# A change to a kernel

A Trainium2 kernel in raw Bass. Each change is traced through the code before it is run; then its result is given, and at the end why.

## The inputs

From the reference program:

~~~python
D_MODEL = 1024
BATCH = 1
SEQ = 256
DEPTH = 2
HEAD_DIM = 64
HGRN_WIDTH = D_MODEL // 4
HGRN_HEADS = HGRN_WIDTH // HEAD_DIM
HGRN_KEY_DIM = HEAD_DIM
HGRN_VAL_DIM = HEAD_DIM
HGRN_KEY_WIDTH = HGRN_HEADS * HGRN_KEY_DIM
HGRN_CHUNK = 64
ATTN_WIDTH = 3 * D_MODEL // 8
ATTN_HEADS = ATTN_WIDTH // HEAD_DIM
DILATED_PAIRS = ((128, 1), (512, 4), (2048, 16))
ATTN_BLOCK = 128
NUM_BUCKETS = 32
MAX_DISTANCE = 2048
SSM_WIDTH = D_MODEL - HGRN_WIDTH - ATTN_WIDTH
SSM_HEADS = SSM_WIDTH // HEAD_DIM
SSM_GROUPS = 2
SSM_STATE = 128
SSM_CONV = 4
SSM_CHUNK = 64
SSM_CONV_CH = SSM_WIDTH + 2 * SSM_GROUPS * SSM_STATE
MIX_WIDTH = HGRN_WIDTH + ATTN_WIDTH + SSM_WIDTH
IN_SIZES = (HGRN_KEY_WIDTH, HGRN_KEY_WIDTH, HGRN_WIDTH, HGRN_WIDTH, ATTN_WIDTH, ATTN_WIDTH, ATTN_WIDTH, SSM_WIDTH, SSM_CONV_CH, SSM_HEADS)
IN_COLS = 2 * HGRN_KEY_WIDTH + 2 * HGRN_WIDTH + 3 * ATTN_WIDTH + SSM_WIDTH + SSM_CONV_CH + SSM_HEADS
PEER_HEADS = 8
PEER_NKEYS = 128
PEER_DKEY = 128
def setup_inputs(seed=0):
    out = dict(first_inputs(seed))
    for name, value in second_inputs(seed + 1).items():
        if name != "x":
            out[name + "_2"] = value
    return out
def setup_inputs(seed=0):
    import zlib
    import numpy as np
    out = dict(_drawn_inputs(seed))
    spreads = {}
    factors = {'hgrn_norm_w': 6.446,
     'q_norm_w': 8.0,
     'k_norm_w': 8.0,
     'rel_bias': 3.554,
     'ssm_d': 5.503,
     'ssm_norm_w': 3.073,
     'ffn_norm_w': 8.0,
     'peer_w_query': 2.682,
     'peer_sub_keys': 2.692,
     'peer_down': 2.978,
     'peer_up': 2.681,
     'norm_mix_2': 4.598,
     'norm_ffn_2': 2.954,
     'norm_final_2': 8.21,
     'rg_conv_b_2': 3.059,
     'rg_b_a_2': 29.031,
     'rg_b_x_2': 22.028,
     'nsa_b_gate_2': 64.0,
     'nsa_pe_k_2': 64.0,
     'nsa_pe_v_2': 64.0}
    for name, (base, spread) in spreads.items():
        noise = np.random.default_rng([zlib.crc32(name.encode()), seed]).standard_normal(out[name].shape)
        drawn = base * np.exp(spread * noise) if base else spread * noise
        out[name] = jnp.asarray(drawn.astype(out[name].dtype))
    for name, factor in factors.items():
        out[name] = (out[name] * factor).astype(out[name].dtype)
    return out
~~~

## The kernel

This version passes the check below. Parts that the changes do not touch are left out, as marked.

~~~python
from contextlib import ExitStack
import numpy as np
import concourse.bass as bass
from concourse import mybir
F32 = mybir.dt.float32
U32 = mybir.dt.uint32
U8 = mybir.dt.uint8
ALU = mybir.AluOpType
ACT = mybir.ActivationFunctionType
AX = mybir.AxisListType
P = 128
T = 256
TT = T // P
D = 1024
KD = D // P
DEPTH = 2
HD = 64
SLOT = KD * 512
SLOTS = 3
EPS = 1e-6
U_I, U_G, U_Q, U_K, U_V, U_Z = 0, 256, 512, 896, 1280, 1664
IN_ORDER = (0, 5, 6, 1, 2, 3, 4)
AH = 6
SH = 6
SG = 2
PH = 8
TOPK = 16
NKEYS = 128
HYBRID_BLOCKS = 11
NSA_BLOCKS = 9
RG_BLOCKS_N = 7
STEPS_MLP = 32
RING = 4
NEG = -1.0e30
NUM_BUCKETS = 32
MAX_DISTANCE = 2048
NH = 16
NG = 4
NC = 15
ROWS = 64 * 3 + 384 + 6
COLS = 8 + 8 + 28 + 7 + 1
DT_TOK = 152
GT0, GT1, GT2 = 192, 160, 152
HALF = NKEYS // 2
GROUP = 4
GROUPS = DT_TOK // GROUP
TILES0, TILES1, TILES2 = 64, 32, 8
TILES = TILES0 + TILES1 + TILES2
GBUF = 4
CUT = tuple(HALF + 3 + 31 * n // 20 for n in range(GROUPS))
LATE_TILES = range(HALF, NKEYS, 2)
ROUTE_ORDER = (1, 0)
ROUTE_TILES = (1, 1, 1, 1, 2, 2)
EARLY_PAIR_AT = (28, 31, 35, 39, 41, 43, 46, 49, 59, 62)
EXP_AT = (15, 54)
WIDE, NARROW = 4, 4
CANDS = WIDE * TOPK + (TOPK - WIDE) * NARROW
CHOICE_AT = 62
# ... lines 59 to 64 stand in the diff
    return SLOT_ORDER[section][b % SLOTS]
def loads_until(section, b):
# ... lines 67 to 72 stand in the diff
    return (i + 2 * layer) % RING
def gated_before(s):
    return GROUP * sum(c < s for c in CUT)
def parts(s):
    g = gated_before(s)
    return (g > 0) + (g < DT_TOK)
def kept(s):
    return 2 + sum(parts(i) for i in range(s + 1)) + sum(c < s - 1 for c in CUT)
def put_by(s):
    return kept(s) + (s - 1 in CUT)
class Chain:
    def __init__(self, eng, sem):
        self.eng, self.sem, self.n = eng, sem, 0
    def add(self, ins):
        self.n += 1
        ins.then_inc(self.sem, 1)
    def sync(self):
        self.eng.wait_ge(self.sem, self.n)
    def link(self, ins):
        self.add(ins)
        self.sync()
def program(nc, I, out):
    ctx = ExitStack()
    with ctx:
        def sb(n, s, d=F32):
            return ctx.enter_context(nc.sbuf_tensor(n, s, d))
        ring = sb("weight_ring", [P, SLOTS * SLOT])
        X = sb("residual", [P, TT, D])
        HT = sb("hidden_T", [P, KD, T])
        arena = sb("arena", [P, 32768])
        ident = sb("identity", [P, P])
        hmask = sb("level_masks", [P, 8, P], U8)
        causal = sb("causal_T", [P, P])
        anti = sb("anti_identity", [P, P])
        iota = sb("iota_row", [P, P])
        pcols = sb("column_params", [P, DEPTH, COLS])
        prows = sb("row_params", [P, DEPTH, ROWS])
        pdts = sb("dt_params", [SH, DEPTH, 4])
        rcol = sb("rg_params", [P, 80])
        lball = sb("lower_bounds", [P, DEPTH, 2])
        lbs = sb("lower_bound_now", [P, DEPTH, 2, 2])
        subks = sb("sub_keys_T", [P, DEPTH, NKEYS])
        stat = sb("statistics", [P, 256])
        zrow = sb("zeros", [P, T])
        fold = sb("fold_parts", [P, 64 + 32 + 32])
        pick8 = sb("pick_eight", [P, P])
        pack = sb("choice_pack", [P, 2, P])
        picked = sb("choice_by_pair", [P, 2, TILES])
        adot = sb("pair_dots", [P, 8])
        cpair = sb("pair_weights", [P, 8])
        bank = [ctx.enter_context(nc.psum_tensor(f"bank{i}", [P, 512], F32)) for i in range(8)]
        class Places:
            def __init__(self, at=0):
                self.at = at
            def __call__(self, *dims):
                n = int(np.prod(dims))
                v = arena[:, self.at:self.at + n]
                self.at += n
                assert self.at <= 32768, self.at
                if len(dims) == 1:
                    return v
                names = "abcde"[:len(dims)]
                return v.rearrange(f"p ({' '.join(names)}) -> p {' '.join(names)}",
                                   **{c: s for c, s in zip(names[1:], dims[1:])})
        at = Places()
        QC = at(512)
        U = at(TT, 2048)
        XC = at(7, T)
        DT = at(T)
        MIX = at(TT, D)
        TOEP = at(AH, T)
        QK, SQ = at(TT, 12, HD), at(TT, 12, HD)
        QKT = at(6, T)
        PR = at(AH, 384)
        PT = at(AH, 3, P)
        SHARED_AT = at.at
        GE, LC, reset, BC = at(512), at(512), at(512), at(512)
        EX_AT = at.at
        EX = at(8, 512)
        KEY_AT = at.at
        KEY = at(512)
        QL, KL = at(2, 512), at(2, 512)
        AD_AT = at.at
        AD = at(TT, 4, P)
        AX01 = at(4, P)
        OH, OS, GS = at(TT, 4, HD), at(TT, 4, HD), at(TT, 4, HD)
        sel = at(SH, P)
        at2 = Places(SHARED_AT)
        ones, dtv, cum, tmp1, tmp2, tmp3, tmp4 = (at2(T) for _ in range(7))
        assert at2.at <= EX_AT
        at2 = Places(EX_AT)
        XV, XA = at2(7, T), at2(7, T)
        assert at2.at <= KEY_AT
        at2 = Places(EX_AT)
        YS, YQ = at2(TT, 384), at2(TT, 384)
        assert at2.at <= EX_AT + 7 * T
# ... lines 169 to 171 left out
        assert at2.at <= AD_AT
# ... lines 173 to 177 left out
        XN = at4(TT, D)
        JUNK = at4(TT, D)
        HACT = arena[:, 0:NKEYS * DT_TOK].rearrange("p (n t) -> p n t", t=DT_TOK)
# ... lines 181 to 187 left out
        early_scores = at4(16, NKEYS)
        assert at4.at <= NKEYS * DT_TOK
        at4 = Places(NKEYS * DT_TOK)
        PAIR = at4(GBUF, 2 * D)
        ACC, GX = at4(3, D), at4(2, D)
        at4 = Places(NKEYS * DT_TOK)
        S1 = (early_scores, at4(16, NKEYS))
        EQ = (CAND[:, 1, :, :].rearrange("p h (i j) -> p h i j", j=16), S1[1].rearrange("p (h i) n -> p h (i n)", h=PH)
              .rearrange("p h (i j) -> p h i j", j=16))
        at4 = Places(NKEYS * DT_TOK + 2 * 2 * D)
        QT = at4(PH, T)
        at5 = Places(2 * TT * D)
        YG, RG_Y, XR, RG_R, RG_I, RG_T, RG_V, RG_A = (at5(KD, T) for _ in range(8))
        rt = at5(8, 8)
        at6 = Places(2 * TT * D)
# ... lines 203 to 211 left out
        OA = at6(TT, D)
# ... lines 213 to 215 left out
        assert at5.at <= 24576 and at6.at <= 24576
# ... lines 217 to 222 left out
        nrow = at6(48 + D)
        scratch = ring[:, 2 * SLOT:3 * SLOT]
# ... lines 225 to 245 left out
        stream_names = "step_loaded0 step_loaded1 step_loaded2 step_loaded3 step_used hidden_ready stream_added dve_chain".split()
        peer_names = (
            "gate_bent gate_exp_ready choice_ready choice_turned choice_T "
            "onehots_equal onehots_ready gates_product hidden_kept gated late_gated routing_done pack_ready "
# ... lines 250 to 252 left out
        late_names = (
            "rg_gates rg_gate_act rg_half rg_tanh rg_root_in rg_root rg_state "
            "cmp_hidden cmp_bias cmp_biased cmp_act cmp_out cmp_copied nsa_scores nsa_biased nsa_negmax nsa_probs "
            "nsa_turned nsa_PT nsa_product nsa_copied nsa_gates nsa_loaded final_out"
        ).split()
        names = front_names + stream_names + peer_names + mlp_names + late_names
        S = {n: ctx.enter_context(nc.semaphore(n)) for n in names}
        block_loaded = [ctx.enter_context(nc.semaphore(f"block_loaded{i}")) for i in range(SLOTS)]
        cols_loaded = ctx.enter_context(nc.semaphore("cols_loaded"))
        params_loaded = ctx.enter_context(nc.semaphore("params_loaded"))
        zeros_ready = ctx.enter_context(nc.semaphore("zeros_ready"))
        first_loaded = ctx.enter_context(nc.semaphore("first_loaded"))
        const_loaded = ctx.enter_context(nc.semaphore("const_loaded"))
        bias_product = ctx.enter_context(nc.semaphore("bias_product"))
        masks_ready = ctx.enter_context(nc.semaphore("masks_ready"))
        bounds_exp = ctx.enter_context(nc.semaphore("bounds_exp"))
        bounds_done = ctx.enter_context(nc.semaphore("bounds_done"))
        bias_ready = ctx.enter_context(nc.semaphore("bias_ready"))
        bias_stored = ctx.enter_context(nc.semaphore("bias_stored"))
        section_done = ctx.enter_context(nc.semaphore("section_done"))
        section_open = ctx.enter_context(nc.semaphore("section_open"))
        section_passed = ctx.enter_context(nc.semaphore("section_passed"))
        pack_moved = ctx.enter_context(nc.semaphore("pack_moved"))
        pair_loaded = [ctx.enter_context(nc.semaphore(f"pair_loaded{i}")) for i in range(GBUF)]
        out_stored = ctx.enter_context(nc.semaphore("out_stored"))
        toep_dram = nc.dram_tensor("distance_bias_scratch", (AH, 384), F32, kind="Internal").ap()
        block = ctx.enter_context(nc.Block())
        def section_end(eng, n):
            eng.drain().then_inc(section_done, 1)
            eng.wait_ge(section_open, n + 1)
            eng.sem_inc(section_passed, 1)
        @block.sync
        def _(sp):
            def block(n, b, load):
                s = slot_of(n, b)
                sp.dma_start(ring[:, s * SLOT:(s + 1) * SLOT], load(b)).then_inc(block_loaded[s], 16)
            def dense(n, load, loaded=SLOTS):
                for b in range(loaded, SECTION_BLOCKS[n]):
                    if b >= SLOTS:
                        sp.wait_ge(S["proj_done"], 2 * (b - SLOTS + 1) + 2 * (b == HYBRID_BLOCKS - 1))
                    block(n, b, load)
            def clear(group):
                for name in group:
                    sp.sem_clear(S[name])
            def mixer_loads():
                sp.dma_start(TOEP, bass.AP(tensor=toep_dram.tensor, offset=0, ap=[[1, P], [384, AH], [1, T]])).then_inc(
                    S["toeplitz_loaded"], 16)
                sp.dma_start(sel[0:SH, :, :], I["c_sel"]).then_inc(S["sel_loaded"], 16)
            def stream(n, steps, load, ahead=None):
                sp.wait_ge(S["proj_done"], 2 * SECTION_BLOCKS[n])
                for r in range(RING):
                    sp.dma_start(ring[:, r * 2048:(r + 1) * 2048], load(r)).then_inc(S[f"step_loaded{r}"], 16)
                if ahead:
                    sp.wait_ge(S["hidden_ready"], 1)
                    sp.wait_ge(S["hidden_act"], 1)
                    sp.wait_ge(S["hidden_gated"], 1)
                    clear(front_names)
                with sp.Fori(1, steps // RING) as it:
                    for r in range(RING):
                        sp.wait_ge(S["step_used"], it * RING + (r - RING + 1))
                        sp.dma_start(ring[:, r * 2048:(r + 1) * 2048], load(it * RING + r)).then_inc(
                            S[f"step_loaded{r}"], 16)
                if ahead:
# ... lines 316 to 343 stand in the diff
                sp.sem_inc(section_passed, 1)
                clear(group)
                sp.drain().then_inc(section_open, 1)
            hybrid_block = [lambda b: I["dense_h"][0, b], lambda b: I["dense_h"][1, b]]
            sp.dma_start(X[:], I["x"].rearrange("b (t p) d -> p (b t) d", p=P)).then_inc(first_loaded, 16)
            sp.dma_start(ident[:], I["c_ident"]).then_inc(first_loaded, 16)
            block(0, 0, hybrid_block[0])
            for dst, name in ((lball, "lower_bounds_in"), (arena[:, 30300:31324].rearrange("p (l t) -> p l t", t=P), "c_masks"),
                              (causal, "c_causal"), (anti, "c_anti"), (iota, "c_iota")):
                sp.dma_start(dst[:], I[name]).then_inc(const_loaded, 16)
            sp.dma_start(arena[0:NUM_BUCKETS + 1, 31600:31600 + AH], I["rel_bias_aug"]).then_inc(const_loaded, 16)
            sp.dma_start(arena[0:NUM_BUCKETS + 1, 31700:31700 + 384], I["c_bucket"]).then_inc(const_loaded, 16)
            block(0, 1, hybrid_block[0])
            block(0, 2, hybrid_block[0])
            sp.wait_ge(bias_ready, 1)
            sp.dma_start(toep_dram, arena[0:AH, 32200:32200 + 384]).then_inc(bias_stored, 16)
            sp.wait_ge(bias_stored, 16)
            rg_block = lambda b: I["dense_rg"][b]
# ... lines 362 to 372 stand in the diff
                src = I[name].partition_broadcast(P) if name == "rows_nsa" else I[name]
                sp.dma_start(dst, src).then_inc(S["nsa_loaded"], 16)
            dense(2, rg_block)
            stream(2, STEPS_MLP, lambda i: I["mlp"][0, i], nsa_block)
            section_clear(2, stream_names + mlp_names)
            dense(3, nsa_block)
            stream(3, STEPS_MLP, lambda i: I["mlp"][1, i])
            y = out["y"].rearrange("b (t p) d -> p (b t) d", p=P)
            for tt in range(TT):
                sp.wait_ge(S["final_out"], tt + 1)
                sp.dma_start(y[:, tt, :], XN[:, tt, :]).then_inc(out_stored, 16)
            sp.wait_ge(out_stored, 16 * TT)
        @block.tensor
        def _(pe):
            mm = nc.tensor.matmul
            section = [0]
            def turn(o, i, n=P):
                return nc.tensor.transpose(o, i, ident[0:n, 0:n])
            def norm(count):
                for _ in range(16):
                    mm(bank[1][:, 0:P], ident[:], ident[:], start=True, stop=True)
                for tt in range(TT):
                    pe.wait_ge(S["norm_scaled"], count * TT + tt + 1)
                    for kq in range(2):
                        for k in range(4):
                            last = turn(bank[tt * 2 + kq][:, k * P:(k + 1) * P],
                                        XN[:, tt, (kq * 4 + k) * P:(kq * 4 + k + 1) * P])
                        last.then_inc(S["norm_turned"], 1)
            def turn_rows(src, turned):
                for tt in range(TT):
                    for kq in range(2):
                        for k in range(4):
                            last = turn(bank[tt * 2 + kq][:, k * P:(k + 1) * P],
                                        src[:, tt, (kq * 4 + k) * P:(kq * 4 + k + 1) * P])
                        last.then_inc(turned, 1)
            def blk(b):
                s = slot_of(section[0], b)
                pe.wait_ge(block_loaded[s], 16 * loads_until(section[0], b))
                if b >= 2:
                    pe.wait_ge(S["proj_out_act"], b - 1)
                    pe.wait_ge(S["proj_out_dve"], b - 1)
                return ring[:, s * SLOT:(s + 1) * SLOT].rearrange("p (k n) -> p k n", k=KD)
            def rows(b, src, n=512, between={}):
                w = blk(b)
                for tt in range(TT):
                    for k in range(KD):
                        last = mm(bank[4 + 2 * (b % 2) + tt][:, 0:n], src[:, k, tt * P:(tt + 1) * P], w[:, k, 0:n],
                                  start=k == 0, stop=k == KD - 1)
                        if k < KD - 1 and (tt, k) in between:
                            between[tt, k]()
                    last.then_inc(S["proj_done"], 1)
            def out_rows(first):
                w = [blk(first), blk(first + 1)]
                for tt in range(TT):
                    for c in range(2):
                        for k in range(KD):
                            last = mm(bank[4 + 2 * ((first + c) % 2) + tt][:], HT[:, k, tt * P:(tt + 1) * P], w[c][:, k, :],
                                      start=k == 0, stop=k == KD - 1)
                        last.then_inc(S["proj_done"], 1)
            def out_halves(first, src, ready):
                w = [blk(first), blk(first + 1)]
                for k0 in (0, KD // 2):
# ... lines 435 to 453 left out
            def stream(steps):
                outs = [bank[4 + o] for o in range(4)]
                def up(i, r):
                    pe.wait_ge(S[f"step_loaded{r}"], i * (16 // RING) + 16 if isinstance(i, int) else i * 4 + 16)
                    for k in range(KD):
                        last = mm(bank[r % 2][:, 0:T], ring[:, r * 2048 + k * P:r * 2048 + (k + 1) * P], HT[:, k, :],
                                  start=k == 0, stop=k == KD - 1)
                    last.then_inc(S["hidden_ready"], 1)
                def down(i, r, first=False, final=False):
                    pe.wait_ge(S["hidden_gated"], i + (r + 1))
                    for o in range(4):
                        last = mm(outs[o][:], act_c[:, r, (o // 2) * P:(o // 2 + 1) * P],
                                  ring[:, r * 2048 + 1024 + (o % 2) * 512:r * 2048 + 1024 + (o % 2 + 1) * 512],
                                  start=first, stop=final)
                        if final or o == 3:
                            last.then_inc(S["step_used"], 1)
                up(0, 0)
                up(0, 1)
                for r in range(RING):
                    down(0, r, first=r == 0)
                    up(RING if r + 2 >= RING else 0, (r + 2) % RING)
                with pe.Fori(1, steps // RING - 1) as it:
                    for r in range(RING):
                        down(it * RING, r)
                        up(it * RING + (RING if r + 2 >= RING else 0), (r + 2) % RING)
                i = steps - RING
                for r in range(RING):
                    down(i, r, final=r == RING - 1)
                    if r + 2 < RING:
                        up(i, r + 2)
            pe.wait_ge(first_loaded, 32)
            def hybrid(l):
# ... lines 486 to 601 left out
                columns(2, tiles=3, small=SH, between={(1, 3): lambda: level(1), (2, 0): lambda: level(2), (2, 3): lambda: level(3),
                                                       (2, 6): lambda: level(4), (3, 2): lambda: level(5), (3, 5): lambda: level(6)})
                rows(3, HT, between={(0, 0): lambda: level(7), (0, 3): lambda: level(8)})
                rows(4, HT, between={(0, 1): hgrn_product, (0, 4): ssm_groups, (1, 6): ssm_small})
                rows(5, HT, between={(0, 4): ssm_rows})
                rows(6, HT, between={(0, 2): ssm_product, (1, 2): qk_turn})
                for h in range(4):
                    att_scores(h)
                att_turn(0)
                att_scores(4)
                att_turn(1)
                att_values(0)
                att_scores(5)
                for h in range(2, AH):
                    att_turn(h)
                    att_values(h - 1)
                att_values(AH - 1)
                pe.wait_ge(S["mix_part"], 4)
                turn_rows(MIX, S["mix_turned"])
                pe.wait_ge(S["mix_T"], 4)
                out_rows(7)
                norm(1)
                pe.wait_ge(S["norm_hidden"], 8)
                columns(9)
                columns(10)
                pe.wait_ge(S["proj_out_act"], 11)
                pe.wait_ge(S["proj_out_dve"], 11)
                pe.wait_ge(params_loaded, 80)
                for tt in ROUTE_ORDER:
                    for h in range(PH):
                        for c in range(2):
                            last = mm(bank[tt * 4 + h // 4 * 2 + c][:, (h % 4) * P:(h % 4 + 1) * P],
                                      QT[64 * c:64 * c + 64, h, tt * P:(tt + 1) * P], subk[64 * c:64 * c + 64, :],
                                      start=True, stop=True)
                            if h % 4 == 3:
                                last.then_inc(S["key_scores"], 1)
                pe.wait_ge(S["hidden_kept"], 2)
                for k in range(KD):
                    for rep in range(2):
                        mm(bank[4 + k // 4][64 * rep:64 * rep + 64, (k % 4) * P:(k % 4 + 1) * P], HT[:, k, GT0:T], ident[:],
                           start=True, stop=True)
                    for rep in range(4):
                        last = mm(bank[6 + k // 4][32 * rep:32 * rep + 32, (k % 4) * P:(k % 4 + 1) * P], HT[:, k, GT1:GT0], ident[:],
                                  start=True, stop=True)
                last.then_inc(S["pair_rows"], 1)
                peer(l)
            def peer(l):
                def hidden(s):
                    i, r = s // 2, buffer_of(l, s // 2)
                    pe.wait_ge(S[f"step_loaded{r}"], 16 * (i // RING + 1))
                    pe.wait_ge(S["hidden_kept"], kept(s - 3) if s >= 3 else 2)
                    w = ring[:, r * 2048 + (s % 2) * 1024:r * 2048 + (s % 2 + 1) * 1024]
                    for k in range(KD):
                        last = mm(bank[s % 3][:, 0:DT_TOK], w[:, k * P:(k + 1) * P], HT[:, k, 0:DT_TOK],
                                  start=k == 0, stop=k == KD - 1)
                    last.then_inc(S["hidden_ready"], 1)
                def gates(n):
                    pe.wait_ge(S["onehots_ready"], GROUP * (n + 1))
                    if n >= 5:
                        pe.wait_ge(S["gated"], n - 4)
                    for j in range(GROUP):
                        last = mm(bank[3 + n % 5][:, j * P:(j + 1) * P], OH1[:, n % 3, j, :], OH2[:, n % 3, j, :],
# ... lines 664 to 677 stand in the diff
                    hidden(s)
                pe.wait_ge(S["choice_ready"], 6)
                for w, src in enumerate((N1, N2, TS)):
                    turn(bank[3 + w][:, 0:P], src[:, 0, :, :].rearrange("p a b -> p (a b)"))
                    turn(bank[3 + w][:, P:DT_TOK], src[0:DT_TOK - P, 1, :, :].rearrange("p a b -> p (a b)"),
                         DT_TOK - P).then_inc(S["choice_turned"], 1)
                for s in range(CHOICE_AT, HALF):
                    hidden(s)
                for s in range(HALF, NKEYS):
                    hidden(s)
                    for n in range(GROUPS):
                        if CUT[n] == s:
                            gates(n)
                pe.wait_ge(S["gated"], GROUPS)
                pe.wait_ge(S["hidden_kept"], kept(CUT[-1] + 2))
                for s in range(NKEYS):
                    if s > CUT[0]:
                        pe.wait_ge(S["late_gated"], s - CUT[0])
                    back(s)
                    if s == LATE_ROWS_AT:
                        for k in range(KD):
                            last = mm(bank[2 + k // 4][0:TILES2, (k % 4) * P:(k % 4 + 1) * P], HT[:, k, GT2:GT1], ident[:],
                                      start=True, stop=True)
                        last.then_inc(S["pair_rows"], 1)
                    if s == LATE_ROWS_AT + 24:
                        pe.wait_ge(S["pair_rows"], 8)
# ... lines 704 to 710 stand in the diff
                    mm(bank[2 + q][GT0 - P:P, :], fold[:, 0:64], ACC[:, 0, q * 512:(q + 1) * 512], start=True, stop=True)
                    mm(bank[2 + q][GT1 - P:GT0 - P, :], fold[:, 64:96], ACC[:, 1, q * 512:(q + 1) * 512], start=True, stop=True)
                    mm(bank[2 + q][0:GT1 - P, :], fold[:, 96:128], ACC[:, 2, q * 512:(q + 1) * 512], start=True, stop=True)
                pe.wait_ge(S["down_copied"], 4)
                for k in range(KD):
                    last = turn(bank[k // 4][:, (k % 4) * P:(k % 4 + 1) * P], OT[:, k, 0:P])
                last.then_inc(S["back_turned"], 1)
                for k in range(KD):
                    last = turn(bank[2 + k // 4][0:DT_TOK - P, (k % 4) * P:(k % 4 + 1) * P], OT[:, k, P:DT_TOK])
                last.then_inc(S["back_turned"], 1)
            for l in range(DEPTH):
                section[0] = l
                hybrid(l)
                section_end(pe, l)
            section[0] = DEPTH
            norm(0)
            pe.wait_ge(S["norm_hidden"], 4)
            for b in range(3):
                columns(b)
            w = blk(3)
            for n in range(4):
                pe.wait_ge(S["conv_done"], n + 1)
                for j in range(2):
                    c = 2 * n + j
                    if c >= 4:
                        pe.wait_ge(S["rg_gate_act"], 2 * (c - 3))
                    for g in range(2):
                        for k in range(2):
                            last = mm(bank[c % 4][:, g * T:(g + 1) * T],
                                      w[:, 2 * n + k, g * 256 + j * P:g * 256 + (j + 1) * P], XR[:, 2 * n + k, :],
                                      start=k == 0, stop=k == 1)
                    last.then_inc(S["rg_gates"], 1)
            pe.wait_ge(S["rg_gates"], KD)
            pe.sem_inc(S["proj_done"], 2)
            columns(4)
            out_halves(5, RG_Y, S["rg_state"])
            norm(1)
            pe.wait_ge(S["norm_hidden"], 8)
            stream(STEPS_MLP)
            section_end(pe, DEPTH)
            section[0] = DEPTH + 1
            norm(0)
            pe.wait_ge(S["norm_hidden"], 4)
            for b in range(3):
                columns(b)
            for b in (3, 4):
                w = blk(b)
                for tt in range(TT):
                    for k in range(KD):
                        mm(bank[b - 3][:, tt * 256:(tt + 1) * 256], HT[:, k, tt * P:(tt + 1) * P], w[:, k, 256:512],
                           start=k == 0, stop=k == KD - 1)
                for g in range(NG):
                    for half in range(2):
                        for k in range(KD):
                            last = mm(bank[4 + 2 * (b % 2) + g // 2][64 * half:64 * half + 64, (g % 2) * T:(g % 2 + 1) * T],
                                      w[:, k, g * HD:(g + 1) * HD], HT[:, k, :], start=k == 0, stop=k == KD - 1)
                    if g % 2:
                        last.then_inc(S["proj_done"], 1)
            rows(5, HT, 48)
            blk(6)
            w1 = ring[:, 0:SLOT].rearrange("p (w r n) -> p w r n", w=2, r=32)
            pe.wait_ge(S["nsa_loaded"], 16 * 6)
# ... lines 773 to 848 left out
        def _(pool):
            for l in range(DEPTH):
# ... lines 851 to 855 left out
                for j in range(TILES):
# ... lines 857 to 868 left out
                    pool.indirect_dma_start(PAIR[:, j % GBUF, :], None, I["expert_rows"],
# ... lines 870 to 872 left out
            section_end(pool, DEPTH)
        @block.scalar
        def _(act):
# ... lines 876 to 889 left out
            act.dma_start(pcols[:], I["cols_h"].rearrange("l p c -> p l c")).then_inc(cols_loaded, 16)
            for l in range(DEPTH):
                act.dma_start(prows[:, l, :], I["rows_h"][l].partition_broadcast(P)).then_inc(params_loaded, 16)
            act.dma_start(pdts[:, :, 0:2], I["dts_h"].rearrange("l h c -> h l c")).then_inc(params_loaded, 16)
            act.dma_start(subks[:], I["subk_h"].rearrange("l p n -> p l n")).then_inc(params_loaded, 16)
            act.dma_start(rcol[:], I["cols_rg"]).then_inc(params_loaded, 16)
            act.wait_ge(first_loaded, 32)
            def hybrid(l):
# ... lines 898 to 974 left out
                def hidden(s):
                    g = gated_before(s)
                    act.wait_ge(S["hidden_ready"], s + 1)
                    if g:
                        if s - 3 > CUT[0]:
                            act.wait_ge(S["late_gated"], s - 3 - CUT[0])
# ... lines 981 to 983 left out
                def gates_ahead(n):
                    act.wait_ge(S["gated"], n + 1)
                    A(HACT[:, CUT[n] + 1:NKEYS, GROUP * n:GROUP * (n + 1)],
                      bank[3 + n % 5][:].rearrange("p (t n) -> p n t", t=GROUP)[:, CUT[n] + 1:NKEYS, :], ACT.Copy).then_inc(
# ... lines 988 to 1014 left out
                for s in range(HALF, NKEYS):
                    hidden(s)
                    for n in range(GROUPS):
                        if CUT[n] == s - 1:
# ... lines 1019 to 1021 left out
                    for n in range(3, GROUPS):
                        if CUT[n - 3] + 2 == s:
# ... lines 1024 to 1042 left out
            def stream_act(steps, func):
                with act.Fori(0, steps // RING) as it:
                    for r in range(RING):
                        act.wait_ge(S["hidden_ready"], it * RING + (r + 1))
                        A(act_g[:, r % 2, :], bank[r % 2][:, 0:T], func).then_inc(S["hidden_act"], 1)
            for l in range(DEPTH):
# ... lines 1049 to 1076 left out
            section_end(act, DEPTH)
# ... lines 1078 to 1118 left out
        def _(dve):
# ... lines 1120 to 1124 left out
            def norm_rows(count, tt, weights=None):
                dve.wait_ge(S["norm_squares"], TT * count + tt + 1)
                V.tensor_scalar(SST[:, 2 + tt:3 + tt], SST[:, tt:tt + 1], 1.0 / D, EPS, ALU.mult, ALU.add).then_inc(S["norm_mean"], 1)
# ... lines 1128 to 1174 left out
            def hybrid(l):
# ... lines 1176 to 1179 left out
                if l == 0:
# ... lines 1181 to 1187 left out
                    V.tensor_tensor(lball[:], lball[:], bc(lo.unsqueeze(1), [P, DEPTH, 2]), ALU.subtract).then_inc(bounds_done, 1)
# ... lines 1189 to 1420 left out
                def dot(j):
# ... lines 1422 to 1425 left out
                    rows = PAIR[:, j % GBUF, 0:D]
                    V.tensor_tensor_reduce(out=rows, in0=rows, in1=GX[:, group_of(j) % 2, :], scale=1.0, scalar=0.0, op0=ALU.mult, op1=ALU.add,
                                           accum_out=adot[:, j % 6:j % 6 + 1]).then_inc(S["pair_dot"], 1)
                def weigh(j):
                    dve.wait_ge(S["pair_weight"], j + 1)
                    rows, c = PAIR[:, j % GBUF, D:2 * D], cpair[:, j % 6:j % 6 + 1]
                    acc = ACC[:, group_of(j), :]
                    if j in (0, TILES0, TILES0 + TILES1):
                        V.tensor_scalar(acc, rows, c, None, ALU.mult).then_inc(S["pair_added"], 1)
                    else:
                        dve.wait_ge(S["pair_added"], j)
                        V.scalar_tensor_tensor(acc, rows, c, acc, ALU.mult, ALU.add).then_inc(S["pair_added"], 1)
# ... lines 1438 to 1529 left out
                link(V.scalar_tensor_tensor(pack[:, 1, :], N1[:, 1, :, :].rearrange("p a b -> p (a b)"), float(NKEYS),
# ... lines 1531 to 1549 left out
                def keep(n):
                    c = CUT[n] + 1
                    dve.wait_ge(S["gates_product"], n + 1)
                    dve.wait_ge(S["hidden_kept"], kept(CUT[n]))
                    h = HACT[:, 0:c, GROUP * n:GROUP * (n + 1)]
                    V.tensor_tensor(h, h, bank[3 + n % 5][:].rearrange("p (t n) -> p n t", t=GROUP)[:, 0:c, :], ALU.mult).then_inc(
                        S["gated"], 1)
                def late(s):
                    g = gated_before(s)
                    dve.wait_ge(S["hidden_kept"], put_by(s))
                    V.tensor_tensor(HACT[:, s, 0:g], LATE[:, s % 3, 0:g], HACT[:, s, 0:g], ALU.mult).then_inc(S["late_gated"], 1)
# ... lines 1561 to 1565 left out
                for s in range(HALF, NKEYS):
                    if s > CUT[0]:
                        late(s)
                    for n in range(GROUPS):
                        if CUT[n] == s:
                            keep(n)
                            if n + 3 < GROUPS:
# ... lines 1573 to 1586 left out
            def stream_dve(steps, gated):
                with dve.Fori(0, steps // RING) as it:
                    for r in range(RING):
                        dve.wait_ge(S["hidden_act"], it * RING + (r + 1))
                        g = act_g[:, r % 2, :]
                        V.tensor_tensor(act_c[:, r, :], g, WT[:, bass.ds(it * RING + r, 1), :].rearrange("p a b -> p (a b)") if gated else g,
                                        ALU.mult).then_inc(S["hidden_gated"], 1)
                for o in range(4):
                    dve.wait_ge(S["step_used"], steps + o)
# ... lines 1596 to 1598 left out
            for l in range(DEPTH):
# ... lines 1600 to 1660 left out
            section_end(dve, DEPTH)
# ... lines 1662 to 1740 left out
            norm_added(7, ncol[:, 8:16])
            stream_dve(STEPS_MLP, False)
            for tt in range(TT):
                norm_rows(2, tt, nrow[:, 48:48 + D])
def t5_bucket(dist):
    exact = NUM_BUCKETS // 2
    d = np.maximum(dist, 1).astype(np.float32)
    large = exact + (np.log(d / exact) / np.log(MAX_DISTANCE / exact) * (NUM_BUCKETS - exact)).astype(np.int32)
    return np.where(dist < exact, dist, np.minimum(large, NUM_BUCKETS - 1)).astype(np.int32)
def constants():
    c = {}
    c["c_ident"] = np.eye(P, dtype=np.float32)
    c["c_anti"] = np.ascontiguousarray(np.eye(P, dtype=np.float32)[::-1])
    c["c_iota"] = np.tile(np.arange(P, dtype=np.float32), (P, 1))
    s, t = np.arange(P)[:, None], np.arange(P)[None, :]
    c["c_causal"] = (t >= s).astype(np.float32)
    masks = np.zeros((P, 8, P), np.float32)
    masks[:, 0] = s == t
    for lv in range(1, 8):
        b = 1 << (lv - 1)
        masks[:, lv] = (s // (2 * b) == t // (2 * b)) & ((s // b) % 2 == 0) & ((t // b) % 2 == 1)
    c["c_masks"] = masks
    sel = np.zeros((SH, SH, P), np.float32)
    for h in range(SH):
        sel[h, h] = 1.0
    c["c_sel"] = sel
    dist = T - 1 - np.arange(384)
    ok = np.maximum(dist, 0)
    times = sum(((ok % dil == 0) & (ok <= 128 * dil)).astype(int) for dil in (1, 4, 16))
    times = np.where(dist >= 0, times, 0)
    onehot = np.zeros((NUM_BUCKETS + 1, 384), np.float32)
    seen = times > 0
    onehot[t5_bucket(ok)[seen], np.arange(384)[seen]] = 1.0
    onehot[NUM_BUCKETS] = np.where(seen, np.log(np.maximum(times, 1)), NEG).astype(np.float32)
    c["c_bucket"] = onehot
    i = np.arange(P)[:, None]
    key, late, end = i - np.arange(P), P + i - np.arange(T), np.arange(NC) * 16 + 31
    d = np.concatenate([key, late, i - end, key, late, P + i - end], 1)
    c["c_distance"] = np.where(d >= 0, d, -NEG).astype(np.float32)
    c["c_valid"] = np.stack([np.arange(P) >= 31, np.ones(P, bool)], 1).astype(np.float32)
    return c
def blocks_of(w, n=512):
    rows, cols = w.shape
    pad = -cols % n
    if pad:
        w = np.concatenate([w, np.zeros((rows, pad), w.dtype)], 1)
    v = w.reshape(KD, P, (cols + pad) // n, n).transpose(2, 1, 0, 3)
    return v.reshape(-1, P, KD * n)
def by_column(v):
    return v.reshape(-1, P).T
def layouts(a):
    m = dict(constants())
    m["x"] = a["x"]
    m["rel_bias_aug"] = np.concatenate([a["rel_bias"], np.ones((1, AH), np.float32)])
    m["lower_bounds_in"] = a["hgrn_lower_bounds"].reshape(DEPTH, 2, P).transpose(2, 0, 1)
    m["dense_h"] = np.stack([np.concatenate([blocks_of(a["w_in"][l])[list(IN_ORDER)], blocks_of(a["w_out"][l]), blocks_of(a["peer_w_query"][l])])
                             for l in range(DEPTH)])
    m["cols_h"] = np.stack([np.concatenate([
        by_column(a["attn_norm_w"][l]), by_column(a["ffn_norm_w"][l]),
        a["ssm_conv_w"][l].reshape(4, 7, P).transpose(2, 1, 0).reshape(P, 28), by_column(a["ssm_conv_b"][l]),
        np.full((P, 1), l * NKEYS * NKEYS, np.float32)], 1) for l in range(DEPTH)])
    m["rows_h"] = np.concatenate([a["hgrn_norm_w"], a["q_norm_w"], a["k_norm_w"], a["ssm_norm_w"], a["ssm_d"]], 1)
    m["dts_h"] = np.stack([a["ssm_dt_bias"], a["ssm_a_log"]], 2)
# ... lines 1804 to 1811 stand in the diff
    m["dense_rg"] = np.concatenate([rg_in[2:4], rg_in[0:1], blocks_of(gates), rg_in[1:2], blocks_of(a["rg_w_out_2"][0])])
    m["cols_rg"] = np.concatenate([
        by_column(a["norm_mix_2"][0]), by_column(a["norm_ffn_2"][0]),
        a["rg_conv_w_2"][0].reshape(4, KD, P).transpose(2, 1, 0).reshape(P, 32), by_column(a["rg_conv_b_2"][0]),
        by_column(a["rg_b_a_2"][0]), by_column(a["rg_b_x_2"][0]), by_column(a["rg_lambda_2"][0])], 1)
    w1 = np.stack([a["nsa_w1_k_2"][0], a["nsa_w1_v_2"][0]]).reshape(2, 32, HD, HD).transpose(2, 0, 1, 3).reshape(HD, -1)
    m["dense_nsa"] = np.concatenate([blocks_of(a["nsa_w_in_2"][0]), np.concatenate([w1, w1])[None], blocks_of(a["nsa_w_out_2"][0])])
    m["cols_nsa"] = np.concatenate([by_column(a["norm_mix_2"][1]), by_column(a["norm_ffn_2"][1])], 1)
    m["rows_nsa"] = np.concatenate([a["nsa_b_gate_2"][0], a["norm_final_2"]])
    pe = np.stack([a["nsa_pe_k_2"][0], a["nsa_pe_v_2"][0]]).transpose(2, 0, 1)
    m["pe_nsa"] = np.concatenate([pe, pe])
    m["w2_nsa"] = np.stack([a["nsa_w2_k_2"][0], a["nsa_w2_v_2"][0]], 1)
    f = a["mlp_w_up_2"].shape[2] // P
    up = a["mlp_w_up_2"].reshape(2, KD, P, f, P).transpose(0, 3, 2, 1, 4).reshape(2, f, P, D)
    m["mlp"] = np.concatenate([up, a["mlp_w_down_2"].reshape(2, f, P, D)], 3)
    return {k: np.ascontiguousarray(v) for k, v in m.items()}
def kernel(**inputs):
    from concourse import bacc
    from concourse.bass_utils import run_bass_kernel_spmd
    arrays = layouts({k: np.asarray(v) for k, v in inputs.items()})
    nc = bacc.Bacc("TRN2", target_bir_lowering=False, num_devices=1)
    ins = {n: nc.dram_tensor("in_" + n, a.shape, mybir.dt.from_np(a.dtype), kind="ExternalInput").ap() for n, a in arrays.items()}
    y = nc.dram_tensor("y_out", (1, T, D), F32, kind="ExternalOutput").ap()
    program(nc, ins, {"y": y})
    r = run_bass_kernel_spmd(nc, [{"in_" + n: a for n, a in arrays.items()}], core_ids=[0])
    return r.results[0]["y_out"]
~~~

## The check

Each version is built for the chip and then run in the instruction-level simulator with its race detector on. The run must end, and the outputs must be finite and agree with the reference within bounds. A version can fail by a data race, a semaphore race, a deadlock, NaN or inf, wrong values, a read of memory that it has not written, or a refusal by the build. The simulator fills memory that was never written with NaN and refuses most reads of bytes that still belong to an earlier tile.

## Change 1, to the kernel above

~~~diff
--- before.py
+++ after.py
@@ -59,6 +59,7 @@
 LATE_ROWS_AT = 48
 LATE_ROWS_PAIR = 70
 PAIRS = NKEYS
+BACKS = NKEYS // 4
 SECTION_BLOCKS = (HYBRID_BLOCKS, HYBRID_BLOCKS, RG_BLOCKS_N, NSA_BLOCKS)
 SLOT_ORDER = ((0, 1, 2), (2, 0, 1), (2, 1, 0), (0, 1, 2))
 def slot_of(section, b):
@@ -67,6 +68,8 @@
     s = slot_of(section, b)
     earlier = sum(slot_of(n, i) == s for n in range(section) for i in range(SECTION_BLOCKS[n]))
     return earlier + b // SLOTS + 1
+def back_slot(layer, d):
+    return ((layer % 2, 1 - layer % 2, 2))[d % SLOTS]
 def group_of(j):
     return 0 if j < TILES0 else 1 if j < TILES0 + TILES1 else 2
 def buffer_of(layer, i):
@@ -316,28 +319,34 @@
                     for b in range(SLOTS):
                         sp.wait_ge(S["step_used"], steps - 2 if b == 0 else steps + 3)
                         block(n + 1, b, ahead)
-            def peer(l, load, ahead):
+            def peer(l, load, load_back, ahead):
                 last_in_slot = {slot_of(l, b): b for b in range(HYBRID_BLOCKS)}
-                for i in range(PAIRS):
+                for i in range(PAIRS // 2):
                     r = buffer_of(l, i)
                     if i < RING:
                         sp.wait_ge(S["proj_done"], 2 * last_in_slot[r // 2] + 2)
-                    elif i < PAIRS // 2 + RING:
+                    else:
                         sp.wait_ge(S["hidden_ready"], 2 * (i - RING + 1))
+                    sp.dma_start(ring[:, r * 2048:(r + 1) * 2048], load(i)).then_inc(S[f"step_loaded{r}"], 16)
+                for d in range(BACKS):
+                    s = back_slot(l, d)
+                    if d < 2:
+                        sp.wait_ge(S["hidden_ready"], NKEYS - 4 + 4 * d)
+                    elif d == 2:
+                        sp.wait_ge(S["gated"], GROUPS)
+                        sp.wait_ge(S["late_gated"], NKEYS - 1 - CUT[0])
                     else:
-                        sp.wait_ge(S["step_used"], i - RING + 1 - PAIRS // 2)
-                    sp.dma_start(ring[:, r * 2048:(r + 1) * 2048], load(i)).then_inc(S[f"step_loaded{r}"], 16)
-                    if i == PAIRS // 2 + 16:
+                        sp.wait_ge(S["step_used"], d - 2)
+                    sp.dma_start(ring[:, s * SLOT:(s + 1) * SLOT], load_back(d)).then_inc(S[f"step_loaded{d % SLOTS}"], 16)
+                    if d == 8:
                         sp.wait_ge(S["hidden_kept"], kept(NKEYS - 1))
-                        sp.wait_ge(S["gated"], GROUPS)
                         clear(front_names[:len(front_names) // 2])
-                    if i == PAIRS // 2 + 20:
+                    if d == 10:
                         clear(front_names[len(front_names) // 2:])
-                sp.wait_ge(S["late_gated"], NKEYS - 1 - CUT[0])
                 sp.wait_ge(S["pair_added"], TILES - GBUF)
                 for b in range(SLOTS):
                     if b:
-                        sp.wait_ge(S["step_used"], PAIRS // 2 - 4 + 2 * b)
+                        sp.wait_ge(S["step_used"], BACKS - 2 + b)
                     block(l + 1, b, ahead)
             def section_clear(n, group):
                 sp.wait_ge(section_done, n * 4 + 4)
@@ -362,11 +371,11 @@
             nsa_block = lambda b: I["dense_nsa"][b]
             mixer_loads()
             dense(0, hybrid_block[0])
-            peer(0, lambda i: I["experts"][0, i], hybrid_block[1])
+            peer(0, lambda i: I["experts_down"][0, i], lambda d: I["experts_up"][0, d], hybrid_block[1])
             section_clear(0, stream_names + peer_names)
             mixer_loads()
             dense(1, hybrid_block[1])
-            peer(1, lambda i: I["experts"][1, i], rg_block)
+            peer(1, lambda i: I["experts_down"][1, i], lambda d: I["experts_up"][1, d], rg_block)
             section_clear(1, stream_names)
             for dst, name in ((ncol, "cols_nsa"), (nrow, "rows_nsa"), (ZC[:, :, 2, 0:32], "pe_nsa"), (W2[0:64], "w2_nsa"), (dcon, "c_distance"),
                               (valid, "c_valid")):
@@ -664,14 +673,14 @@
                                   start=True, stop=True)
                     last.then_inc(S["gates_product"], 1)
                 def back(s):
-                    i = NKEYS // 2 + s // 2
-                    r = buffer_of(l, i)
-                    pe.wait_ge(S[f"step_loaded{r}"], 16 * (i // RING + 1))
-                    w = ring[:, r * 2048 + (s % 2) * 1024:r * 2048 + (s % 2 + 1) * 1024]
+                    d = s // 4
+                    pe.wait_ge(S[f"step_loaded{d % SLOTS}"], 16 * (PAIRS // 2 // RING + d // SLOTS + 1))
+                    at = back_slot(l, d) * SLOT + (s % 4) * 1024
+                    w = ring[:, at:at + 1024]
                     for k in range(KD):
                         last = mm(bank[4 + k // 2][:, (k % 2) * DT_TOK:(k % 2 + 1) * DT_TOK], w[:, k * P:(k + 1) * P], HACT[:, s, :],
                                   start=s == 0 and k % 2 == 0, stop=s == NKEYS - 1, skip_group_check=True)
-                    if s % 2:
+                    if s % 4 == 3:
                         last.then_inc(S["step_used"], 1)
                     return last
                 for s in range(CHOICE_AT):
@@ -704,7 +713,7 @@
                         for q in range(2):
                             last = mm(bank[2 + q][:], pick8[0:TILES2, :], GX[0:TILES2, 0, q * 512:(q + 1) * 512], start=True, stop=True)
                         last.then_inc(S["pair_rows"], 1)
-                pe.wait_ge(S["step_used"], PAIRS // 2)
+                pe.wait_ge(S["step_used"], BACKS)
                 pe.sem_inc(S["down_done"], 1)
                 pe.wait_ge(S["pair_added"], TILES)
                 for q in range(2):
@@ -1804,8 +1813,9 @@
     m["subk_h"] = a["peer_sub_keys"].transpose(0, 1, 3, 2).reshape(DEPTH, P, NKEYS)
     down = a["peer_down"].reshape(DEPTH, NKEYS, NKEYS, KD, P).transpose(0, 2, 4, 3, 1).reshape(DEPTH, NKEYS, P, D)
     up = a["peer_up"].reshape(DEPTH, NKEYS, NKEYS, D).transpose(0, 2, 1, 3)
-    pairs = lambda v: v.reshape(DEPTH, NKEYS // 2, 2, P, D).transpose(0, 1, 3, 2, 4).reshape(DEPTH, NKEYS // 2, P, 2 * D)
-    m["experts"] = np.concatenate([pairs(down), pairs(up)], 1)
+    by_steps = lambda v, n: v.reshape(DEPTH, NKEYS // n, n, P, D).transpose(0, 1, 3, 2, 4).reshape(DEPTH, NKEYS // n, P, n * D)
+    m["experts_down"] = by_steps(down, 2)
+    m["experts_up"] = by_steps(up, 4)
     m["expert_rows"] = np.concatenate([a["peer_down"].reshape(-1, D), a["peer_up"].reshape(-1, D)], 1)
     gates = np.concatenate([a["rg_w_a_2"][0], a["rg_w_x_2"][0]], 2).reshape(D, 512)
     rg_in = blocks_of(a["rg_w_in_2"][0])
~~~

### Trace

1. The hunks, in order.
- `BACKS = 32`.
- `back_slot`: layer 0 gives slots 0,1,2; layer 1 gives 1,0,2.
- SP `peer`: 64 down loads (2048 columns), then 32 up loads (4096 columns) on `step_loaded{d % 3}`. Waits move among `hidden_ready`, `gated`, `late_gated` and `step_used`. Clears move to d=8 and d=10, and the next section's blocks get new counts.
- Calls: `I["experts_down"]`, `I["experts_up"]`.
- PE `back`: a quarter of a slot per s, `step_used` every fourth s.
- PE end: `step_used >= BACKS`.
- Layouts: `by_steps` with n=2 and n=4.

2. Layout. `up` is [DEPTH,128,P,1024] and `by_steps(up,4)` gives [DEPTH,32,P,4096]. Column (s%4)*1024 of step s//4 holds expert column s. `back` reads `at = slot*4096 + (s%4)*1024`, 1024 wide, so s=0 reads 0..1023 of the slot and s=127 reads step 31, quarter 3. The DMA source is [128,4096] and the destination slice is [128,4096]. `down` keeps its pairs. Names match `ins`, which is built from `arrays`. The values are right.

3. Down loads, layer 0. `buffer_of(0,i)=i%4`. i=0 and 1 wait `proj_done` 20 (slot 0, block 9); i=2 and 3 wait 22 (block 10). i=4 waits `hidden_ready` 2, so s=0 and 1 have freed buffer 0. i=63 waits 120, so i=59 (s=118,119) is done. Each `step_loaded{r}` receives 16 loads, total 256. These waits are as before.

4. First up loads, layer 0. d=0 goes to slot 0, buffers 0 and 1, last used by i=60 and 61 (s=120..123). `hidden_ready >= 124` covers them. d=1 goes to slot 1, last used by i=62 and 63, and waits 128. d=2 goes to slot 2, the scratch that holds gate temporaries. It waits `gated` 38 and `late_gated` 127-67=60; late runs for s=68..127, which is 60 increments. The full contents of the scratch are in lines left out, so other tenants cannot be listed.

5. Semaphore values, layer 0. `back` for d=0 waits `step_loaded0 >= 16*(16+0+1)=272`, d=1 the same on `step_loaded1`, d=3 waits 288 on `step_loaded0`, and d=31 waits 16*(16+10+1)=432 on `step_loaded1`. Could d=0 be in flight beside an earlier load on `step_loaded0`? The last one is i=60, and hidden(120) waited for its 256 before `hidden_ready` reached 121. d=0 issues at 124. On `step_loaded1` i=61 was consumed at s=122, and d=1 issues at 128. On `step_loaded2` i=62 was consumed at s=124. All three close in layer 0.

6. Steady state. d=3 waits `step_used` 1, so d=0 is consumed; d=16 waits 14 and reuses d=13's slot; d=31 waits 29 and reuses d=28's. Each reuse also follows PE's wait on the previous load of the same semaphore.

7. Next blocks after layer 0: b=0 goes to slot 2, b=1 to slot 0, b=2 to slot 1. b=1 waits `step_used` 31 and slot 0's last step is d=30, so it closes; b=2 waits 32 and d=31 closes. b=0 has no `step_used` wait because of `if b:`. Slot 2's last step is d=29, which needs `step_used` 30, and SP's last such wait was 29. Only `pair_added >= 100` stands before the write. Printed PE lines tie late pair rows to s=48 and s=72, not to s=119. Whether the ACT or DVE tile loop passes `down_done` before tile 100 is in lines left out. Formerly no stream used slot 2. This is a possible data race, open on the printed lines.

8. Layer 1, memory. `buffer_of(1,i)=(i+2)%4`: i=60→2, 61→3, 62→0, 63→1. d=0 goes to slot 1, buffers 2 and 3, with s=120..123 done at 124. d=1 goes to slot 0 at 128. The bytes are guarded.

9. Layer 1, semaphores. Does the name swap with the slot? No: d=0 increments `step_loaded0`, while its slot's earlier loads used `step_loaded2` and `step_loaded3`. The last down load on `step_loaded0` is i=62, issued at `hidden_ready` 118 and read by hidden(124), whose wait is `step_loaded0 >= 16*(62//4+1)=256`. SP issues d=0 at `hidden_ready >= 124`, meaning s=0..123 done. Nothing in that wait requires hidden(124) to have passed its own.

10. So at that point i=62 may still be in flight with `step_loaded0` between 240 and 256, and d=0 adds 16 more in pieces. PE's wait for 256 can be met by part of each load. Does issue on the same SP queue order them? The Trainium skill's page on DMA bandwidth and descriptors says that completion is not FIFO per issuing engine, and that two DMAs in flight on one semaphore can fill each other's count; it asks for one semaphore per slot in flight. No other wait by SP observes i=62's completion. A wait that different increments can meet follows from printed lines alone. The consequence could be hidden(124) reading stale buffer 0.

11. The other two in layer 1: d=1 on `step_loaded1` beside i=63 waits 128, after hidden(126) has taken that load. d=2 on `step_loaded2` beside i=60 is long past. Only d=0 is exposed.

12. Clears. d=8 follows `hidden_kept` in full and `gated` 38 from d=2; `step_used` is 6 there against 13 steps (s=25) before, so PE is past s=23. d=10 follows `step_used` 8. PE has left the projection phase. `step_loaded` and `step_used` are cleared only after `section_done`. The lists of names are partly left out, but no printed wait on a front name follows in PE.

13. PSUM. `back` still writes banks 4 to 7 with the same start and stop; `step_used` now fires on s=3,7,..,127, 32 increments, matching `BACKS`. Space in the ring is unchanged and no new operand kind appears.

14. Weighing. Two gaps were found. The slot 2 reload in step 7 lies earlier, in layer 0, but unseen waits on the tile loop may order it. The `step_loaded0` overlap in step 9 is fully fixed by printed lines and absent only if the detector credits one queue with completion order. The forecast is a semaphore race in layer 1, with a data race on slot 2 as the main alternative.

Verdict before the run: it fails with a semaphore race (chance of passing: 10 in 100).

### Result

The version failed with a data race.

~~~text
RaceCondition: Single-core race (core 0)
WRITE(weight_ring) without proper synchronization with prior op READ(weight_ring) which is PE instruction #2728, but this WRITE is only synchronized with PE instructions through #2727. The current op is SDMA packets on HWDGE queue of SP (qSPDynamicHW) engines 0,1,2,3,4,5,6,7,8,9,10,11,12,13,14,15 (#119 on engine 0).
Prior Instruction I-4209 :  PE Matmult wait:S[step_loaded2]>=416 out=[dt.float32@bank4_set:[[512, 128], [1, 152]]] in=[dt.float32@arena_set+17632:[[32768, 128], [1, 152]], dt.float32@weight_ring_set+8192:[[12288, 128], [1, 128]]] start_tensor_calc=False stop_tensor_calc=False tile_size=(128, 128) tile_position=(0, 0) 
Current Instruction I-340 :  SP DMACopy wait:S[pair_added]>=100 out=[dt.float32@weight_ring_set+8192:[[12288, 128], [1, 4096]]] in=[dt.float32@in_dense_h_set+5767168:[[4096, 128], [1, 4096]]] queue=qSPDynamicHW mode=Copy oob_is_err=True cce_op=AluOpType.bypass single_packet=False ant_dge_precooked=True  update:S[block_loaded2]+=16
~~~

## Trying a fix

Step 7: the 416 is d=29's `step_loaded2` count, offset 8192 is slot 2, and I-340 is block b=0, which needs `step_used` 30. Removing `if b:` supplies it in both layers. Step 9's `step_loaded0` overlap also needs mending: semaphores should rotate with `buffer_of`.

~~~diff
--- before.py
+++ after.py
@@ -338,5 +338,6 @@
                     else:
                         sp.wait_ge(S["step_used"], d - 2)
-                    sp.dma_start(ring[:, s * SLOT:(s + 1) * SLOT], load_back(d)).then_inc(S[f"step_loaded{d % SLOTS}"], 16)
+                    sp.dma_start(ring[:, s * SLOT:(s + 1) * SLOT], load_back(d)).then_inc(
+                        S[f"step_loaded{buffer_of(l, d % SLOTS)}"], 16)
                     if d == 8:
                         sp.wait_ge(S["hidden_kept"], kept(NKEYS - 1))
@@ -346,6 +347,5 @@
                 sp.wait_ge(S["pair_added"], TILES - GBUF)
                 for b in range(SLOTS):
-                    if b:
-                        sp.wait_ge(S["step_used"], BACKS - 2 + b)
+                    sp.wait_ge(S["step_used"], BACKS - 2 + b)
                     block(l + 1, b, ahead)
             def section_clear(n, group):
@@ -675,5 +675,5 @@
                 def back(s):
                     d = s // 4
-                    pe.wait_ge(S[f"step_loaded{d % SLOTS}"], 16 * (PAIRS // 2 // RING + d // SLOTS + 1))
+                    pe.wait_ge(S[f"step_loaded{buffer_of(l, d % SLOTS)}"], 16 * (PAIRS // 2 // RING + d // SLOTS + 1))
                     at = back_slot(l, d) * SLOT + (s % 4) * 1024
                     w = ring[:, at:at + 1024]
~~~

The next blocks wait for `step_used` 30, 31 and 32, which match d=29, 30 and 31 in both layers. In layer 1 the up loads use semaphores 2, 3 and 0; their last down loads, i=60, 61 and 62, are consumed before d=0, 1 and 2 issue. Each semaphore still starts from 256, so the counts hold. Left-out tenants of slot 2 remain a small risk in layer 1. A pass is likely. Chance of passing: 87 in 100.

The patched version passed the check.

The pass bears out the `step_used` 30 wait as the cure: it adds only the order slot 2's reload needs and keeps the whole up stream. The `buffer_of` renaming adds no wait; it was not run alone, so the run does not show whether the check would have reported step 9's overlap. The patched version was not run on a chip.

## Why change 1 failed

The printed code and the message decide the case: a load may overwrite a slot only after its last reader, and `pair_added` counts expert tiles, not `back` reads. Before the change the stream used buffers 0 to 3 only, slots 0 and 1, so `if b:` was sound. A run on a chip could go wrong too: no wait holds the DMA back from weights still being read, though whether it lands early depends on timing.

The trace in hindsight. Step 7 reached the fault and left it open on waits in the tile loop, whose lines are left out. The last printed `pair_rows` increment in `back`'s loop is at s=72, and `down_done` is raised only after s=127. Nothing printed makes `pair_added` 100 depend on s=116..119, and the message shows that no unprinted wait does.

Step 14 ranked it wrongly. It preferred the layer 1 fault because unseen waits might order the slot 2 write, although, as it says itself, that write comes earlier, at the end of layer 0's `peer`, before any layer 1 expert load.

Steps 9 and 10 do hold as a second fault: the increments of d=0 are ordered neither after the wait of hidden(124) nor after those of i=62. The patched version does not have it: layer 1's d=0 uses `step_loaded2`, whose last down load, i=60, is consumed before `hidden_ready` reaches 124.

To carry over. When a stream is spread onto a buffer it did not use before, recheck every later write into that buffer, especially a wait skipped for one index such as `if b:`, against the count that its last new reader raises. Where two faults are both real, the one that comes first in the program is the likelier to be reported.
